# DMA issue spread over the Pool and ACT queues, a separate staging tag for activations, re-divided weight buffers, a smaller DMA scratch and one square moved to ScalarE

A Trainium2 kernel in Tile, reviewed for correctness before it was run.

## The reference

~~~python
import jax, jax.numpy as jnp
from jax import lax
import numpy as np
D_MODEL = 1024
BATCH = 1
SEQ = 2048
DEPTH = 1
DEC_BATCH = 8
DEC_SEQ = 8
PAST_LEN = 16384
PAGE_SIZE = 128
RET_HEADS = 4
RET_DK = 128
RET_DV = 128
RET_W = RET_HEADS * RET_DV
GDN_HEADS = 4
GDN_DK = 128
GDN_DV = 128
GDN_W = GDN_HEADS * GDN_DV
MIX_W = RET_W + GDN_W
GDN_CONV_CH = 2 * GDN_HEADS * GDN_DK + GDN_HEADS * GDN_DV
CONV_W = 4
CHUNK = 64
D_FF = 4 * D_MODEL
ROPE_BASE = 10000.0
EPS = 1e-6
IN_SIZES = (RET_HEADS * RET_DK, RET_HEADS * RET_DK, RET_W, RET_W, GDN_CONV_CH, GDN_W, GDN_HEADS, GDN_HEADS)
IN_W = 2 * RET_HEADS * RET_DK + 2 * RET_W + GDN_CONV_CH + GDN_W + 2 * GDN_HEADS
kernel_name = "hybrid_retention_gated_delta_step"
def _rmsnorm(x, w):
    x32 = x.astype(jnp.float32)
    y = x32 * lax.rsqrt(jnp.mean(x32 * x32, axis=-1, keepdims=True) + EPS)
    return (y * w.astype(jnp.float32)).astype(x.dtype)
def _l2norm(x):
    return x * lax.rsqrt(jnp.sum(x * x, axis=-1, keepdims=True) + EPS)
def _rope(x, pos):
    d = x.shape[-1]
    inv_freq = ROPE_BASE ** (-jnp.arange(0, d, 2, dtype=jnp.float32) / d)
    ang = pos[:, None] * inv_freq[None, :]
    cos = jnp.cos(ang)[None, :, None, :]
    sin = jnp.sin(ang)[None, :, None, :]
    x1, x2 = x[..., : d // 2], x[..., d // 2:]
    return jnp.concatenate([x1 * cos - x2 * sin, x1 * sin + x2 * cos], axis=-1)
def _to_chunks(a, C):
    L = a.shape[2]
    N = -(-L // C)
    pad = N * C - L
    a = jnp.pad(a, [(0, 0), (0, 0), (0, pad)] + [(0, 0)] * (a.ndim - 3))
    a = a.reshape(a.shape[:2] + (N, C) + a.shape[3:])
    return jnp.moveaxis(a, 2, 0)
def _from_chunks(o, L):
    o = jnp.moveaxis(o, 0, 2)
    B, H, N, C, d = o.shape
    return o.reshape(B, H, N * C, d)[:, :, :L]
def _retention(q, k, v, logd, S0):
    L = q.shape[2]
    C = min(CHUNK, L)
    causal = jnp.tril(jnp.ones((C, C), dtype=bool))
    def step(S, inp):
        qi, ki, vi, gi = inp
        cum = jnp.cumsum(gi, axis=-1)
        dmat = jnp.exp(jnp.where(causal, cum[..., :, None] - cum[..., None, :], -jnp.inf))
        scores = jnp.einsum('bhid,bhjd->bhij', qi, ki) * dmat
        o = (jnp.einsum('bhcd,bhde->bhce', qi * jnp.exp(cum)[..., None], S)
             + jnp.einsum('bhij,bhje->bhie', scores, vi))
        tail = jnp.exp(cum[..., -1:] - cum)
        S = (jnp.exp(cum[..., -1])[..., None, None] * S
             + jnp.einsum('bhcd,bhce->bhde', ki * tail[..., None], vi))
        return S, o
    S, o = lax.scan(step, S0, (_to_chunks(q, C), _to_chunks(k, C), _to_chunks(v, C), _to_chunks(logd, C)))
    return _from_chunks(o, L), S
def _gated_delta(q, k, v, g, beta, S0):
    L = q.shape[2]
    C = min(CHUNK, L)
    causal = jnp.tril(jnp.ones((C, C), dtype=bool))
    strict = jnp.tril(jnp.ones((C, C), dtype=bool), -1)
    eye = jnp.eye(C, dtype=jnp.float32)
    dk = q.shape[-1]
    def step(S, inp):
        qi, ki, vi, gi, bi = inp
        cum = jnp.cumsum(gi, axis=-1)
        dmat = jnp.exp(jnp.where(causal, cum[..., :, None] - cum[..., None, :], -jnp.inf))
        kk = jnp.einsum('bhid,bhjd->bhij', ki, ki)
        A = jnp.where(strict, bi[..., :, None] * kk * dmat, 0.0)
        rhs = jnp.concatenate([ki * (bi * jnp.exp(cum))[..., None], vi * bi[..., None]], axis=-1)
        sol = lax.linalg.triangular_solve(eye + A, rhs, left_side=True, lower=True, unit_diagonal=True)
        w, u = sol[..., :dk], sol[..., dk:]
        v_new = u - jnp.einsum('bhcd,bhde->bhce', w, S)
        scores = jnp.einsum('bhid,bhjd->bhij', qi, ki) * dmat
        o = (jnp.einsum('bhcd,bhde->bhce', qi * jnp.exp(cum)[..., None], S)
             + jnp.einsum('bhij,bhje->bhie', scores, v_new))
        tail = jnp.exp(cum[..., -1:] - cum)
        S = (jnp.exp(cum[..., -1])[..., None, None] * S
             + jnp.einsum('bhcd,bhce->bhde', ki * tail[..., None], v_new))
        return S, o
    xs = (_to_chunks(q, C), _to_chunks(k, C), _to_chunks(v, C), _to_chunks(g, C), _to_chunks(beta, C))
    S, o = lax.scan(step, S0, xs)
    return _from_chunks(o, L), S
def _hybrid_mixer(xn, pos_offset, s_ret, s_gdn, s_conv, w_in, conv_w, A_log, dt_bias,
                  ret_norm_w, gdn_norm_w, w_out):
    f32 = jnp.float32
    B, L, _ = xn.shape
    proj = jnp.einsum('bld,de->ble', xn, w_in).astype(f32)
    offs = np.cumsum(IN_SIZES)[:-1].tolist()
    q_r, k_r, v_r, gate_r, qkv_g, z_g, a_g, b_g = jnp.split(proj, offs, axis=-1)
    pos = jnp.arange(L, dtype=f32) + jnp.asarray(pos_offset, f32)
    q_r = _rope(q_r.reshape(B, L, RET_HEADS, RET_DK), pos)
    k_r = _rope(k_r.reshape(B, L, RET_HEADS, RET_DK), pos) * (RET_DK ** -0.5)
    v_r = v_r.reshape(B, L, RET_HEADS, RET_DV)
    log_gamma = jnp.log(1.0 - 2.0 ** (-5.0 - jnp.arange(RET_HEADS, dtype=f32)))
    logd = jnp.broadcast_to(log_gamma[None, :, None], (B, RET_HEADS, L))
    o_r, S_r = _retention(q_r.transpose(0, 2, 1, 3), k_r.transpose(0, 2, 1, 3),
                          v_r.transpose(0, 2, 1, 3), logd, s_ret.astype(f32))
    o_r = _rmsnorm(o_r.transpose(0, 2, 1, 3), ret_norm_w).reshape(B, L, RET_W) * jax.nn.silu(gate_r)
    full = jnp.concatenate([s_conv.astype(f32), qkv_g], axis=1)
    cw = conv_w.astype(f32)
    conv = full[:, 0:L] * cw[0]
    for t in range(1, CONV_W):
        conv = conv + full[:, t:t + L] * cw[t]
    conv = jax.nn.silu(conv)
    new_conv = full[:, -(CONV_W - 1):]
    nqk = GDN_HEADS * GDN_DK
    q_g = _l2norm(conv[..., :nqk].reshape(B, L, GDN_HEADS, GDN_DK)) * (GDN_DK ** -0.5)
    k_g = _l2norm(conv[..., nqk:2 * nqk].reshape(B, L, GDN_HEADS, GDN_DK))
    v_g = conv[..., 2 * nqk:].reshape(B, L, GDN_HEADS, GDN_DV)
    g = -jnp.exp(A_log.astype(f32)) * jax.nn.softplus(a_g + dt_bias.astype(f32))
    beta = jax.nn.sigmoid(b_g)
    o_g, S_g = _gated_delta(q_g.transpose(0, 2, 1, 3), k_g.transpose(0, 2, 1, 3),
                            v_g.transpose(0, 2, 1, 3), g.transpose(0, 2, 1),
                            beta.transpose(0, 2, 1), s_gdn.astype(f32))
    o_g = _rmsnorm(o_g.transpose(0, 2, 1, 3), gdn_norm_w).reshape(B, L, GDN_W) * jax.nn.silu(z_g)
    mix = jnp.concatenate([o_r, o_g], axis=-1).astype(w_out.dtype)
    y = jnp.einsum('ble,ed->bld', mix, w_out).astype(xn.dtype)
    return y, S_r, S_g, new_conv
def _layer(x, pos_offset, s_ret, s_gdn, s_conv, pre_mix_w, w_in, conv_w, A_log, dt_bias,
           ret_norm_w, gdn_norm_w, w_out, post_mix_w, pre_mlp_w, w_up, w_down, post_mlp_w):
    h = _rmsnorm(x, pre_mix_w)
    m, S_r, S_g, new_conv = _hybrid_mixer(h, pos_offset, s_ret, s_gdn, s_conv, w_in, conv_w, A_log,
                                          dt_bias, ret_norm_w, gdn_norm_w, w_out)
    x = x + _rmsnorm(m, post_mix_w)
    h = _rmsnorm(x, pre_mlp_w)
    f = jnp.square(jax.nn.relu(jnp.einsum('bld,df->blf', h, w_up)))
    f = jnp.einsum('blf,fd->bld', f, w_down)
    x = x + _rmsnorm(f, post_mlp_w)
    return x, S_r, S_g, new_conv
def setup_inputs(seed: int = 0) -> dict:
    key = jax.random.key(seed)
    ks = jax.random.split(key, 20)
    f32 = jnp.float32
    nrm = lambda k, s, sc: jax.random.normal(k, s, f32) * sc
    gain = lambda k, s: 1.0 + 0.02 * jax.random.normal(k, s, f32)
    dt = jnp.exp(jax.random.uniform(ks[17], (DEPTH, GDN_HEADS), f32, np.log(1e-3), np.log(1e-1)))
    return {
        "x_prompt": nrm(ks[0], (BATCH, SEQ, D_MODEL), 1.0),
        "x_sample": nrm(ks[1], (DEC_BATCH, DEC_SEQ, D_MODEL), 1.0),
        "state_ret": nrm(ks[2], (DEPTH, DEC_BATCH, RET_HEADS, RET_DK, RET_DV), 0.05),
        "state_gdn": nrm(ks[3], (DEPTH, DEC_BATCH, GDN_HEADS, GDN_DK, GDN_DV), 0.05),
        "state_conv": nrm(ks[4], (DEPTH, DEC_BATCH, CONV_W - 1, GDN_CONV_CH), 1.0),
        "pre_mix_w": gain(ks[5], (DEPTH, D_MODEL)),
        "w_in": nrm(ks[6], (DEPTH, D_MODEL, IN_W), D_MODEL ** -0.5),
        "conv_w": nrm(ks[7], (DEPTH, CONV_W, GDN_CONV_CH), CONV_W ** -0.5),
        "A_log": jnp.log(jax.random.uniform(ks[8], (DEPTH, GDN_HEADS), f32, 1.0, 16.0)),
        "dt_bias": dt + jnp.log(-jnp.expm1(-dt)),
        "ret_norm_w": gain(ks[9], (DEPTH, RET_DV)),
        "gdn_norm_w": gain(ks[10], (DEPTH, GDN_DV)),
        "w_out": nrm(ks[11], (DEPTH, MIX_W, D_MODEL), MIX_W ** -0.5),
        "post_mix_w": gain(ks[12], (DEPTH, D_MODEL)),
        "pre_mlp_w": gain(ks[13], (DEPTH, D_MODEL)),
        "w_up": nrm(ks[14], (DEPTH, D_MODEL, D_FF), D_MODEL ** -0.5),
        "w_down": nrm(ks[15], (DEPTH, D_FF, D_MODEL), D_FF ** -0.5),
        "post_mlp_w": gain(ks[16], (DEPTH, D_MODEL)),
    }
def reference(x_prompt, x_sample, state_ret, state_gdn, state_conv, pre_mix_w, w_in, conv_w, A_log,
              dt_bias, ret_norm_w, gdn_norm_w, w_out, post_mix_w, pre_mlp_w, w_up, w_down, post_mlp_w):
    f32 = jnp.float32
    B = x_prompt.shape[0]
    yp, ys = x_prompt, x_sample
    rp, gp, cp, rs, gs, cs = [], [], [], [], [], []
    for l in range(DEPTH):
        params = (pre_mix_w[l], w_in[l], conv_w[l], A_log[l], dt_bias[l], ret_norm_w[l], gdn_norm_w[l],
                  w_out[l], post_mix_w[l], pre_mlp_w[l], w_up[l], w_down[l], post_mlp_w[l])
        z_r = jnp.zeros((B, RET_HEADS, RET_DK, RET_DV), f32)
        z_g = jnp.zeros((B, GDN_HEADS, GDN_DK, GDN_DV), f32)
        z_c = jnp.zeros((B, CONV_W - 1, GDN_CONV_CH), f32)
        yp, s1, s2, s3 = _layer(yp, 0, z_r, z_g, z_c, *params)
        ys, t1, t2, t3 = _layer(ys, PAST_LEN, state_ret[l], state_gdn[l], state_conv[l], *params)
        rp.append(s1.astype(state_ret.dtype)); gp.append(s2.astype(state_gdn.dtype)); cp.append(s3.astype(state_conv.dtype))
        rs.append(t1.astype(state_ret.dtype)); gs.append(t2.astype(state_gdn.dtype)); cs.append(t3.astype(state_conv.dtype))
    return (yp, ys, jnp.stack(rp), jnp.stack(gp), jnp.stack(cp), jnp.stack(rs), jnp.stack(gs), jnp.stack(cs))
_drawn_inputs = setup_inputs
def setup_inputs(seed=0):
    import zlib
    import numpy as np
    out = dict(_drawn_inputs(seed))
    spreads = {}
    factors = {'ret_norm_w': 48.806,
     'gdn_norm_w': 49.581,
     'post_mix_w': 10.523,
     'pre_mlp_w': 34.263,
     'post_mlp_w': 59.728}
    for name, (base, spread) in spreads.items():
        noise = np.random.default_rng([zlib.crc32(name.encode()), seed]).standard_normal(out[name].shape)
        drawn = base * np.exp(spread * noise) if base else spread * noise
        out[name] = __import__('jax').numpy.asarray(drawn.astype(out[name].dtype))
    for name, factor in factors.items():
        out[name] = (out[name] * factor).astype(out[name].dtype)
    return out
~~~

## The kernel before

This version passed the check below.

Parts that the change does not touch are left out, as marked.

~~~python
from contextlib import ExitStack
import numpy as np
import concourse.bass as bass
import concourse.tile as tile
from concourse import mybir
from concourse._compat import with_exitstack
F32 = mybir.dt.float32
F32R = mybir.dt.float32r
AF = mybir.ActivationFunctionType
ALU = mybir.AluOpType
AX = mybir.AxisListType
P = 128
D_MODEL = 1024
T = 512
NC = T // P
NS = 64
NSEQ = 8
LS = 8
H = 4
DK = 128
PAST = 16384
EPS = 1e-6
KT = D_MODEL // P
UNIT = 256
NU = 264
NF = 4
NG = 8
MMB = 3
LEVELS = (16, 32, 64)
SLEVELS = (1, 2, 4)
BB = 16
NB16 = P // BB
HB = BB // 2
XW = BB * BB + BB
_GAMMA = [1.0 - 2.0 ** (-5.0 - h) for h in range(H)]
C_ID = 0
C_U = 128
C_M = 256
C_BD = C_M + 128 * len(LEVELS)
C_BS = C_BD + 128
C_US = C_BS + 128
C_MS = C_US + NS
C_BM = C_MS + NS * len(SLEVELS)
C_VD = C_BM + NSEQ
C_ER = C_VD + H
C_VDS = C_ER + H
C_ERS = C_VDS + H
C_END = C_ERS + H
C_L = C_END
C_LS = C_L + P
C_ALL = C_LS + NS
# ... lines 52 to 78 left out
def rope_table(nb):
    exps = -np.arange(0, DK, 2, dtype=np.float32) / np.float32(DK)
    inv = (10000.0 ** exps.astype(np.float64)).astype(np.float32)
    pos = np.concatenate([np.arange(nb * T, dtype=np.float32), np.tile(np.arange(LS, dtype=np.float32) + np.float32(PAST), NSEQ)])
# ... lines 83 to 86 left out
TUNE = dict(
# ... lines 88 to 170 left out
                yield x
@with_exitstack
def hybrid_kernel(ctx: ExitStack, tc: tile.TileContext, I, O, NB: int, SB: int):
    nc = tc.nc
    PS = bass.MemoryType.PSUM
    NTM = T + NS
    WB = 6
    RB = 5
    HP = 100
    W = Weave()
    US = 1000.0
    LATS = {k: {n: v * US for n, v in TUNE[k].items()} for k in ("first", "samp", "rest")}
    const = ctx.enter_context(tc.tile_pool(name="const", bufs=1))
    wk = ctx.enter_context(tc.tile_pool(name="wk", bufs=1))
    sm = ctx.enter_context(tc.tile_pool(name="sm", bufs=2))
    mmp = ctx.enter_context(tc.tile_pool(name="mmp", bufs=MMB, space=PS))
    wst = ctx.enter_context(tc.tile_pool(name="wst", bufs=1, space=bass.MemoryType.DRAM))
    drp = ctx.enter_context(tc.tile_pool(name="drp", bufs=2, space=bass.MemoryType.DRAM))
    mxp = ctx.enter_context(tc.tile_pool(name="mxp", bufs=8 - MMB, space=PS))
# ... lines 190 to 193 left out
    def page(shape, tag, dt=F32, bufs=1):
        return wk.tile(shape, dt, tag=tag, name=nm(tag), bufs=bufs)
    def small(shape, tag, dt=F32, bufs=2):
        return sm.tile(shape, dt, tag=tag, name=nm(tag), bufs=bufs)
    def mm():
        return mmp.tile([P, 512], F32, tag="mm", name=nm("mm"))
    def mx():
        return mxp.tile([P, 512], F32, tag="mx", name=nm("mx"))
# ... lines 202 to 205 left out
    V, A, G = nc.vector, nc.scalar, nc.gpsimd
    def act(out, in_, f, **kw):
        return A.activation(out, in_, f, **kw)
    def stt(out, in0, scalar, in1, op0, op1):
        return V.scalar_tensor_tensor(out=out, in0=in0, scalar=scalar, in1=in1, op0=op0, op1=op1)
    def tt(out, a, b, op, eng=None):
        return (eng or V).tensor_tensor(out=out, in0=a, in1=b, op=op)
    def tsc(out, a, s1, s2, op0, op1=None, eng=None):
        if op1 is None:
            return (eng or V).tensor_scalar(out=out, in0=a, scalar1=s1, scalar2=None, op0=op0)
# ... lines 216 to 225 left out
    cst = const.tile([P, C_END], F32, name="cst")
    ident = cst[:, C_ID:C_ID + P]
    U = cst[:, C_U:C_U + P]
# ... lines 229 to 234 left out
    Lr = const.tile([P, P], F32R, name="Lr")
    Lsr = const.tile([NS, NS], F32R, name="Lsr")
    L, Ls = Lr.bitcast(F32), Lsr.bitcast(F32)
    ones = const.tile([P, P], F32, name="ones")
    V.memset(ones, 1.0)
    sel = const.tile([P, NS], F32, name="sel")
    mhalf = const.tile([P, 8], F32, name="mhalf")
    V.memset(mhalf, -0.5)
    xf = const.tile([NC * NB16, XW], F32, name="xf")
# ... lines 244 to 247 left out
    vec = const.tile([P, 2 * KT + 2], F32, name="vec")
    wpre = vec[:, 0:KT]
    nw = const.tile([P, 2], F32, name="nw")
    cw = const.tile([P, 12, 4], F32, name="cw")
    ad = const.tile([P, 2, H], F32, name="ad")
    negA = const.tile([P, H], F32, name="negA")
    dtb = ad[:, 1, :]
    hist = const.tile([P, 12, 3], F32, name="hist")
    V.memset(hist, 0.0)
    scv = const.tile([P, 12, NSEQ, 3], F32, name="scv")
    Sr = const.tile([P, H, P], F32, name="Sr")
    Sg = const.tile([P, H, P], F32, name="Sg")
# ... lines 260 to 280 left out
    def rsqrt(out, in_, n):
        tt(out, in_, mhalf[:in_.shape[0], :n], ALU.pow, eng=G)
    v4 = lambda ps: ps.rearrange("p (c d) -> p c d", c=NC)
    bc4 = lambda ap: ap.unsqueeze(1).to_broadcast([P, NC, P])
    per4 = lambda ap: ap.unsqueeze(2).to_broadcast([P, NC, P])
    stored = {}
    def load_unit(name, idx, n, ncol):
        src = I[name]
        for i in idx:
            src = src[i]
        per = 2 if ncol <= NU else 1
        w = per * ncol
        first = (name, idx) not in stored
        if first:
            stored[name, idx] = [wst.tile([P, 2 * w], F32, tag=nm("ws"), name=nm("ws")) for q in range(n // per)]
        his, los = [], []
        for q in range(n // per):
            fit = lambda t: t.rearrange("p (a c) -> p a c", a=per)
            both = page([P, 4 * NU], "wpc", F32R, bufs=WB)
            hi, lo = fit(both[:, :w]), fit(both[:, w:2 * w])
            if first:
                r = fit(page([P, 2 * NU], "wraw", bufs=RB)[:, :w])
                nc.sync.dma_start(r, src[:, per * q:per * (q + 1), :])
                act(hi, r, AF.Copy)
                tt(lo, r, hi.bitcast(F32), ALU.subtract, eng=(V, G)[TUNE["pool"][q % 4]])
                if NB > 1:
                    nc.sync.dma_start(stored[name, idx][q], both[:, :2 * w].bitcast(F32))
            else:
                nc.sync.dma_start(both[:, :2 * w].bitcast(F32), stored[name, idx][q])
            his.append(hi)
            los.append(lo)
        return (lambda k: his[k // per][:, k % per, :]), (lambda k: los[k // per][:, k % per, :])
    def gemm_tm(ps, a, wu, c0, rows, ks, first=True, last=True):
# ... lines 314 to 316 left out
        for n, k in enumerate(ks):
            lh, ll = ahi[:, k, c0:c0 + rows], alo[:, k, c0:c0 + rows]
            matmul(ps, lh, whi(k), start=(first and n == 0), stop=False)
            matmul(ps, lh, wlo(k), start=False, stop=False)
            matmul(ps, ll, whi(k), start=False, stop=(last and n == len(ks) - 1))
            if n % 2 == 1:
                yield
    def gemm_samp(wd, a, wu):
        ps = mm()
        whi, wlo = wu
        for k in range(KT):
            both = a[0][:, k, T:T + 2 * NS]
            matmul(ps[:, :wd], both, whi(k), start=(k == 0), stop=False)
            matmul(ps[:, :wd], both, wlo(k), start=False, stop=(k == KT - 1))
            if k % 2 == 1:
                yield
# ... lines 333 to 347 left out
    class Block:
        def __init__(self, b):
# ... lines 350 to 357 left out
            self.mixd = drp.tile([H + H, P, NTM], F32, tag="mixd", name=nm("mixd"))
            self.x1d = drp.tile([NTM, D_MODEL], F32, tag="x1d", name=nm("x1d"))
        def key(self, s):
            return f"{s}.{self.b}"
        def keys(self, *ks):
            return tuple(self.key(k) for k in ks if self.samp or k[0] != "s" or k == "sc")
        def x_rows(self, t):
            if t < NC:
                return I["x_prompt"][self.b * T + t * P:self.b * T + (t + 1) * P, :]
# ... lines 367 to 370 left out
        def prep_first(self):
# ... lines 372 to 388 left out
            for t in range(NC):
                for hf in range(2):
                    xv = xt[t][:, hf * T:(hf + 1) * T]
                    act(xv, xv, AF.Square, accum_out=ssq[:, t, hf:hf + 1])
                r = rstd[:, t:t + 1]
                tt(r, ssq[:, t, 0:1], ssq[:, t, 1:2], ALU.add)
                tsc(r, r, 1.0 / D_MODEL, EPS, ALU.mult, ALU.add)
                rsqrt(r, r, 1)
                tt(xF[t], xF[t], wB, ALU.mult, eng=G if t else V)
                dg = page([P, NTM], "raw", bufs=2)[:, :P]
                tsc(dg, ident, r, None, ALU.mult)
                yield (5.0 if t == 0 else 1.5) * US
                ps = pr[:, t * P:(t + 1) * P]
                matmul(ps, ones, dg)
                for kk in range(2):
                    ks, cols = slice(4 * kk, 4 * kk + 4), slice(t * P, (t + 1) * P)
                    tt(xF[t][:, ks], xF[t][:, ks], ps.unsqueeze(1).to_broadcast([P, 4, P]), ALU.mult)
                    act(hhi[:, ks, cols], xF[t][:, ks], AF.Copy)
                    tt(hlo[:, ks, cols], xF[t][:, ks], hhi[:, ks, cols].bitcast(F32), ALU.subtract, eng=G if t and kk else V)
                W.signal(self.key(f"ht{t}"), self.lat["hk"])
                yield 1.0 * US
            W.signal(self.key("h"))
        def stats(self):
            samp = self.samp
            ssh, ssq = small([P, 2, 8], "ssh", bufs=1), small([P, 8], "ssq", bufs=1)
            for t, (c0, rows) in enumerate(self.tiles):
                for hf in range(2):
                    xv = page([P, 2 * NU], "wraw", bufs=RB)[:rows, :T]
                    nc.sync.dma_start(xv, self.x_rows(t)[:, hf * T:(hf + 1) * T])
                    act(xv, xv, AF.Square, accum_out=ssh[:rows, hf, t:t + 1])
                    yield self.lat["st"]
            tt(ssq[:, :NC], ssh[:, 0, :NC], ssh[:, 1, :NC], ALU.add)
            if samp:
                tt(ssq[:NS, NC:NC + 1], ssh[:NS, 0, NC:NC + 1], ssh[:NS, 1, NC:NC + 1], ALU.add)
            rstd = small([P, 8], "rstd", bufs=1)
            tsc(rstd[:, :NC], ssq[:, :NC], 1.0 / D_MODEL, EPS, ALU.mult, ALU.add)
            rsqrt(rstd[:, :NC], rstd[:, :NC], NC)
            if samp:
                tsc(rstd[:NS, NC:NC + 1], ssq[:NS, NC:NC + 1], 1.0 / D_MODEL, EPS, ALU.mult, ALU.add)
                rsqrt(rstd[:NS, NC:NC + 1], rstd[:NS, NC:NC + 1], 1)
            self.rstd = rstd
        def prep(self):
            b, samp, NT, rstd = self.b, self.samp, self.NT, self.rstd
            yield self.lat["rstd"]
            hhi, hlo = self.place()
            dg = page([P, 2 * NU], "wraw", bufs=RB)[:, :T]
            tt(v4(dg), bc4(ident), per4(rstd[:, :NC]), ALU.mult)
            yield self.lat["dg"]
            pr = mx()
            matmul(pr, ones, dg)
            rB = [pr]
            if samp:
                dg = small([NS, NS], "Xs", bufs=1)
                tsc(dg, ident[:NS, :NS], rstd[:NS, NC:NC + 1], None, ALU.mult)
                pr = mx()
                matmul(pr[:, :NS], ones[:NS, :], dg)
                rB.append(pr[:, :NS])
            self.hT = (hhi, hlo)
            for k in range(KT):
                xk = page([P, 2 * NU], "wraw", bufs=RB)[:, :T]
                nc.sync.dma_start(xk, I["xpT"][b, k])
                parts = [(xk, 0, T, rB[0])]
                if samp:
                    xq = small([P, NS], "xq")
                    nc.sync.dma_start(xq, I["xsT"][k])
                    parts.append((xq, T, NT, rB[1]))
                for xv, n0, n1, r in parts:
                    stt(xv, xv, wpre[:, k:k + 1], r, ALU.mult, ALU.mult)
                    act(hhi[:, k, n0:n1], xv, AF.Copy)
                    tt(hlo[:, k, n0:n1], xv, hhi[:, k, n0:n1].bitcast(F32), ALU.subtract)
                if samp:
                    tt(hhi[:, k, NT:NT + NS], xq, hhi[:, k, T:NT].bitcast(F32), ALU.subtract)
                yield self.lat["pace"]
            W.signal(self.key("h"), self.lat["hk"])
        def put_mix(self, e, ps, part, z=None):
            c0, n = ((0, T), (T, NS))[part]
            st = page([P, NTM], "raw", bufs=2) if part == 0 else small([P, NS], "xq")
            st = st[:, :n]
            if z is not None:
                stt(st, ps[:, :n], nw[:, 1:2], z, ALU.mult, ALU.mult)
            else:
                act(st, ps[:, :n], AF.Copy, scale=nw[:, 0:1])
            if self.mix is None:
                nc.gpsimd.dma_start(self.mixd[e, :, c0:c0 + n], st)
                self.away.add((e, part))
            else:
                self.split_mix(e, st, c0, n)
            W.signal(self.key(("e", "s")[part] + str(e)), self.lat["put"])
        def split_mix(self, e, st, c0, n):
            mhi, mlo = self.mix
            act(mhi[:, e, c0:c0 + n], st, AF.Copy)
            lo = mhi[:, e, NTM:NTM + NS] if c0 == T else mlo[:, e, c0:c0 + n]
            tt(lo, st, mhi[:, e, c0:c0 + n].bitcast(F32), ALU.subtract)
        def load_mix(self):
            self.mix = self.place()
            for e in self.order:
                for part in range(2 if self.samp else 1):
                    yield self.key(("e", "s")[part] + str(e))
                    if (e, part) in self.away:
                        c0, n = ((0, T), (T, NS))[part]
                        st = page([P, 2 * NU], "wraw", bufs=RB)[:, :n]
                        nc.sync.dma_start(st, self.mixd[e, :, c0:c0 + n])
                        self.split_mix(e, st, c0, n)
                W.signal(self.key(f"m{e}"), self.lat["mem"])
        def gate_scalars(self, ab):
            samp, nt = self.samp, self.nt
            if samp:
                V.memset(ab[NS:, NC], 0.0)
# ... lines 497 to 499 left out
            y, e, d = s("gy"), s("ge"), s("gd")
            tt(y, av, dtb.unsqueeze(2).to_broadcast([P, H, nt]), ALU.add)
            stt(e, y, -1.0, y, ALU.mult, ALU.min)
            act(e, e, AF.Exp)
# ... lines 504 to 533 left out
            E = small([P, 3, H, NC], "E", bufs=1)
# ... lines 535 to 630 left out
        def gdn_head(self, h):
# ... lines 632 to 676 left out
            XX = quad(get(XXp, "XX"))
            X, XT = XX[:, 0], XX[:, 1]
# ... lines 679 to 684 left out
            for cp in range(0, NC, 2):
                pm = mx().rearrange("p (c a i) -> p c a i", c=2, a=2)
                for c in (cp, cp + 1):
                    matmul(pm[:, c - cp], kq[:, 0, c * P:(c + 1) * P], kq[:, :, c * P:(c + 1) * P])
                tt(mt[:, cp:cp + 2], pm, Dm[:, cp:cp + 2].unsqueeze(2).to_broadcast([P, 2, 2, P]), ALU.mult)
            ym = quad(get(ymp, "ym"))
            Y, ms = ym[:, 0], ym[:, 1]
            nb = NC * NB16
            yf, prod = (ap.rearrange("p c d -> p (c d)") for ap in (Y, ms))
            w = NC * BB
            cm, xc, cm2 = (yf[:, i * w:(i + 1) * w].rearrange("p (c i) -> p c i", c=NC) for i in range(3))
            z, x1, ro = (yf[:, i * w:(i + 1) * w] for i in (2, 3, 3))
            x2, m2 = yf[:, 4 * w:], prod[:, 4 * w:]
            for out, msk in ((cm, bs), (cm2, mask[0])):
                tt(ms, mt[:, :, 0, :], bc4(msk), ALU.mult)
                V.tensor_reduce(out=out, in_=ms.rearrange("p c (b i) -> p c i b", b=NB16), axis=AX.X, op=ALU.add)
            for c in range(NC):
                nc.sync.dma_start(prod[NB16 * c:NB16 * (c + 1), :BB * BB], cm2[:, c, :])
            nc.sync.dma_start(m2, prod[:nb, :BB * BB].unsqueeze(1).to_broadcast([nb, P // nb, BB * BB]))
            xtf = XT.rearrange("p c d -> p (c d)")[:nb]
            wf = xtf[:, :XW]
            w32 = xtf[:, :BB * BB].rearrange("p (j i) -> p j i", j=BB)
            pr = X.rearrange("p c d -> p (c d)")[:nb]
            for c in range(NC):
                nc.sync.dma_start(w32[NB16 * c:NB16 * (c + 1)].rearrange("b j i -> b (j i)"), cm[:, c, :])
            two = lambda ap: ap.rearrange("p (u x) -> p u x", u=2)[:, :, :HB * BB].rearrange("p u (c r) -> p u c r", c=HB)
            xu, wu = two(xf), two(wf)
            for i in range(1, HB):
                prv = pr[:, :2 * i * i].rearrange("p (u a b) -> p u a b", u=2, a=i)
                tt(prv, xu[:, :, :i, :i], wu[:, :, :i, i].unsqueeze(2).to_broadcast([nb, 2, i, i]), ALU.mult)
                V.tensor_reduce(out=xu[:, :, :i, i], in_=prv, axis=AX.X, op=ALU.add)
            cube = [nb, HB, HB, HB]
            prv = pr.rearrange("p (a b c) -> p a b c", a=HB, b=HB)
            yt = xtf[:, XW:XW + HB * HB].rearrange("p (a b) -> p a b", a=HB)
            tt(prv, xs[:, :HB, :HB].unsqueeze(2).to_broadcast(cube),
               w32[:, :HB, HB:].rearrange("p j r -> p r j").unsqueeze(1).to_broadcast(cube), ALU.mult)
            V.tensor_reduce(out=yt, in_=prv, axis=AX.X, op=ALU.add)
            tt(prv, yt.unsqueeze(2).to_broadcast(cube),
               xs[:, HB:, HB:].rearrange("p q r -> p r q").unsqueeze(1).to_broadcast(cube), ALU.mult)
            V.tensor_reduce(out=xs[:, :HB, HB:], in_=prv, axis=AX.X, op=ALU.add)
            g = P // nb
            blocks = xf[:nb, :BB * BB]
            nc.sync.dma_start(x1, blocks.rearrange("p (g x) -> p g x", g=g))
            nc.sync.dma_start(x2, xf[1:nb:2, :BB * BB].unsqueeze(1).to_broadcast([nb // 2, 2 * g, BB * BB]))
            for c in range(NC):
                nc.sync.dma_start(xc[:, c, :], blocks[NB16 * c:NB16 * (c + 1)])
            x1, z, ro = (ap.rearrange("p (r i) -> p r i", r=g) for ap in (x1, z, ro))
            across = lambda ap: ap.rearrange("p (a b) -> p b a", a=BB)
            for r in range(g):
                p1 = prod[:, :BB * BB].rearrange("p (a b) -> p a b", a=BB)
                tt(p1, across(m2), x1[:, r].unsqueeze(1).to_broadcast([P, BB, BB]), ALU.mult)
                V.tensor_reduce(out=z[:, r], in_=p1, axis=AX.X, op=ALU.add)
            p2 = prod.rearrange("p (r a b) -> p r a b", r=2, a=BB)
            for r in range(0, g, 2):
                tt(p2, across(x2).unsqueeze(1).to_broadcast([P, 2, BB, BB]),
                   z[:, r:r + 2].unsqueeze(2).to_broadcast([P, 2, BB, BB]), ALU.mult)
                V.tensor_reduce(out=ro[:, r:r + 2], in_=p2, axis=AX.X, op=ALU.add)
            for c in range(NC):
                nc.sync.dma_start(cm[:, c, :], ro[g * NB16 * c:g * NB16 * (c + 1)].rearrange("p r i -> p (r i)"))
            blk = lambda ap: ap.rearrange("p (b i) -> p b i", b=NB16).unsqueeze(1).to_broadcast([P, NC, NB16, BB])
            spread = lambda ap: ap.unsqueeze(2).to_broadcast([P, NC, NB16, BB])
            xo = ms.rearrange("p c (b i) -> p c b i", b=NB16)
            tt(XT.rearrange("p c (b i) -> p c b i", b=NB16), spread(xc), blk(bd), ALU.mult)
            tt(xo, spread(cm), blk(mask[0]), ALU.mult)
            tt(XT, XT, ms, ALU.subtract)
            pv = mx()
# ... lines 751 to 754 left out
            for n in range(1, len(LEVELS)):
# ... lines 756 to 758 left out
                act(X, px, AF.Copy)
                tt(ms, mt[:, :, 0, :], bc4(mask[n]), ALU.mult, eng=G)
                yield LAT["g2" if n == 1 else "g5"]
                py = v4(mx())
# ... lines 763 to 772 left out
            S = Sg[:, h, :]
            og = X
            so = small([P, 8], "so")
            for c in range(NC):
# ... lines 777 to 780 left out
                R = small([P, P], f"R{st}", bufs=1)
# ... lines 782 to 793 left out
                tt(og[:, c], og[:, c], p3[:, :P], ALU.add)
                act(junk(), og[:, c], AF.Square, accum_out=so[:, c:c + 1])
                if c < NC - 1:
                    yield LAT["c3"]
            if b == NB - 1:
                nc.gpsimd.dma_start(O["gdn_p"][:, h, :], S)
            W.signal(self.key(f"q{h}"), 0.0)
            stt(so[:, :NC], so[:, :NC], 1.0 / DK, eq, ALU.mult, ALU.add)
# ... lines 802 to 808 left out
        def gdn_sample(self, h):
            sc, LAT = self.sc, self.lat
            kq, vz = self.kq[h][1], self.vz[h][1]
            Es, Et, Ds = sc["Es"], sc["Et"], sc["Ds"]
            s = lambda shp, tag: small(shp, tag, bufs=1)
            Ss = page([P, NSEQ, P], "Ss")
            nc.sync.dma_start(Ss, I["state_gdn"][h])
            pk = mx()
            for a in range(2):
                transpose(pk[:NS, a * P:(a + 1) * P], kq[:, a], P)
            ss, cs, rin, nce, ecs = (s([NS, n], t) for n, t in ((2, "sss"), (1, "scs"), (1, "srin"), (1, "nces"), (1, "ecs")))
            for a in range(2):
                act(junk()[:NS], pk[:NS, a * P:(a + 1) * P], AF.Square, accum_out=ss[:, a:a + 1])
            tsc(ss, ss, EPS, None, ALU.add)
            rsqrt(cs, ss[:, 0:1], 1)
# ... lines 824 to 836 left out
            mt = s([NS, 2, NS], "mts")
            tt(mt, pm[:NS, :2 * NS].rearrange("p (a i) -> p a i", a=2), Ds[:, h, :].unsqueeze(1).to_broadcast([NS, 2, NS]), ALU.mult)
            tsc(mt, mt, cs, None, ALU.mult)
            yield LAT["s1"]
# ... lines 841 to 851 left out
            R = vr
# ... lines 853 to 900 left out
            self.put_mix(H + h, po, 1, vz[:, 1])
        def sample_state(self, kts, vn, Ss, dst, etot=None, decay=None):
            for hf in range(2):
                ve = page([P, 4, P], "fs")[:NS]
# ... lines 905 to 916 left out
            nc.gpsimd.dma_start(dst, Ss)
        def rope(self, out, x, tab):
            n, hd = out.shape[1], DK // 2
            tmp = page([P, NTM], "raw", bufs=2)[:, :n]
# ... lines 921 to 931 left out
        def proj_vg(self, h):
# ... lines 933 to 943 left out
            for t, (c0, rows) in enumerate(self.tiles):
# ... lines 945 to 959 left out
                if h == 0:
                    V.tensor_copy(ab[:rows, t, :], ps[:rows, UNIT:NU])
            if h == 0:
                W.spawn(self.gate_scalars(ab), "consts")
            self.vg[h] = get, vd, gt, vds
        def proj_ret(self, h):
            samp, b = self.samp, self.b
            get, vd, gt, vds = self.vg[h]
            rt = get(1).rearrange("p (a i) -> p a i", a=2)
            nc.sync.dma_start(rt, I["rope"][:, :, b * T:(b + 1) * T])
            wu = load_unit("w_ret", (h, 0), KT, UNIT)
            qk = get(2).rearrange("p (a i) -> p a i", a=2)
            qks = rts = None
            if samp:
                qks, rts = small([P, 2, NS], "qks", bufs=1), small([P, 2, NS], "rts", bufs=1)
                nc.sync.dma_start(rts, I["rope"][:, :, NB * T:])
            for a in range(2):
                pss = yield from self.proj_fm(wu, a)
                for (n0, n1), ps in zip(self.halves, pss):
                    m = min(n1, T) - n0
                    self.rope(qk[:, a, n0:n0 + m], ps[:, :m], rt[:, :, n0:n0 + m])
                    if n1 > T:
                        self.rope(qks[:, a], ps[:, m:m + NS], rts)
            pg = get(3).rearrange("p (a c d) -> p a c d", a=2, c=NC)
            W.spawn(self.ret_head(h, qk, vd, gt, pg, rt), W.t + self.lat["r0"])
            if samp:
                self.rs[h] = (qks, vds)
                W.signal(self.key(f"r{h}"), self.lat["rs"])
        def ret_head(self, h, qk, vd, gt, pg, rt):
            LAT = self.lat
            PT, og = pg[:, 0], pg[:, 1]
            qT, kT = (qk[:, a].rearrange("p (c i) -> p c i", c=NC) for a in range(2))
            kt = rt[:, 0].rearrange("p (c d) -> p c d", c=NC)
            pt = mx()
            for c in range(NC):
# ... lines 995 to 1003 left out
            S = Sr[:, h, :]
            so = small([P, 8], "sor")
            for c in range(NC):
# ... lines 1007 to 1012 left out
                tt(og[:, c], og[:, c], pS[:, 2 * P:3 * P], ALU.add)
                act(junk(), og[:, c], AF.Square, accum_out=so[:, c:c + 1])
                if c < NC - 1:
                    yield LAT["r3"]
            if self.b == NB - 1:
                nc.gpsimd.dma_start(O["ret_p"][:, h, :], S)
            stt(so[:, :NC], so[:, :NC], 1.0 / DK, cst[:, C_ER + h:C_ER + h + 1].to_broadcast([P, NC]), ALU.mult, ALU.add)
            rsqrt(so[:, :NC], so[:, :NC], NC)
            for c in range(NC):
# ... lines 1022 to 1027 left out
        def ret_sample(self, h):
            LAT = self.lat
            qT, vds = self.rs[h]
            gam = _GAMMA[h]
            s = lambda shp, tag: small(shp, tag, bufs=1)
            Ss = page([P, NSEQ, P], "Ss")
            nc.sync.dma_start(Ss, I["state_ret"][h])
            pt = mx()
            transpose(pt[:NS, :P], qT[:, 1], P)
            kts = s([NS, P], "kts")
            act(kts, pt[:NS, :P], AF.Copy)
            yield LAT["t1"]
            pp = mx()
# ... lines 1041 to 1044 left out
            for i in range(NSEQ):
                matmul(pq[:, i * LS:(i + 1) * LS], Ss[:, i, :], qT[:, 0, i * LS:(i + 1) * LS])
                yield 0.1 * US
            qS = qT[:, 0]
# ... lines 1049 to 1057 left out
            sos = s([NS, 1], "sos")
            act(junk()[:NS], ogs, AF.Square, accum_out=sos)
            stt(sos, sos, 1.0 / DK, cst[:NS, C_ERS + h:C_ERS + h + 1], ALU.mult, ALU.add)
            rsqrt(sos, sos, 1)
# ... lines 1062 to 1109 left out
        def out_proj(self, then=None):
            tiles, nt = self.tiles, self.nt
            wB = []
            order = self.order
            for e in order[:6]:
                yield self.key(f"m{e}")
            for n, src in enumerate(("post_mix_w", "pre_mlp_w")):
                w = page([P, D_MODEL], "kq", bufs=2) if self.b else page([P, D_MODEL], atag[n])
                nc.sync.dma_start(w, I[src].to_broadcast([P, D_MODEL]))
                wB.append(w)
            m = []
            sq = small([P, 5, 4], "sq", bufs=1)
            def evac(ps, t, rows, u):
                act(mx()[:rows, :UNIT], ps[:rows, :UNIT], AF.Square, accum_out=sq[:rows, t, u:u + 1])
                cols = slice(u * UNIT, (u + 1) * UNIT)
                tt(m[t][:rows, cols], ps[:rows, :UNIT], wB[0][:rows, cols], ALU.mult)
            for u in range(4):
                wu = load_unit("w_out", (u,), KT, UNIT)
# ... lines 1128 to 1130 left out
                if u == 0:
                    for t, (c0, rows) in enumerate(tiles[:MMB]):
                        ps = mm()
                        yield from gemm_tm(ps[:rows, :UNIT], self.mix, wu, c0, rows, order[:6], last=False)
                        held.append(ps)
                    for e in order[6:]:
                        yield self.key(f"m{e}")
                    m += [page([P, D_MODEL], htag[t]) for t in range(nt)]
                for t, (c0, rows) in enumerate(tiles):
                    if t < len(held):
                        ps = held[t]
                        yield from gemm_tm(ps[:rows, :UNIT], self.mix, wu, c0, rows, order[6:], first=False)
                    elif t == NC:
                        ps = yield from gemm_samp(UNIT, self.mix, wu)
# ... lines 1145 to 1150 left out
        def norm2(self, t, m, sq, wB):
# ... lines 1152 to 1155 left out
            with tc.high_priority(offset=HP):
                V.tensor_reduce(out=rx(0), in_=sq[:rows, t, :], axis=AX.X, op=ALU.add)
                tsc(rx(0), rx(0), 1.0 / D_MODEL, EPS, ALU.mult, ALU.add)
                rsqrt(rx(0), rx(0), 1)
            yield self.lat["n1"]
            for hf in range(2):
                x = page([P, NTM], "raw", bufs=2)[:rows, :T]
                nc.sync.dma_start(x, self.x_rows(t)[:, hf * T:(hf + 1) * T])
                mh = mr[:, hf * T:(hf + 1) * T]
                stt(mh, mh, rx(0), x, ALU.mult, ALU.add)
                act(mx()[:rows, :T], mh, AF.Square, accum_out=rx(2 + hf))
            nc.gpsimd.dma_start(self.x1d[c0:c0 + rows, :], mr)
            yield self.lat["n2"]
            with tc.high_priority(offset=HP):
                tt(rx(1), rx(2), rx(3), ALU.add)
                tsc(rx(1), rx(1), 1.0 / D_MODEL, EPS, ALU.mult, ALU.add)
                rsqrt(rx(1), rx(1), 1)
            yield self.lat["n3"]
# ... lines 1174 to 1191 left out
        def up(self, f, wu, ft, mi, n0, n1):
# ... lines 1193 to 1198 left out
            m = min(n1, T) - n0
            parts = [(fhi[:, ft, n0:n0 + m], flo[:, ft, n0:n0 + m], r[:, :m])]
            if n1 > T:
                parts.append((fs[:, ft, 0, :], fs[:, ft, 1, :], r[:, m:w]))
            for hi, lo, v in parts:
                act(hi, v, AF.Square)
            tt(r[:, :w], r[:, :w], r[:, :w], ALU.mult, eng=G)
            for hi, lo, v in parts:
                tt(lo, v, hi.bitcast(F32), ALU.subtract)
        def mlp_up(self, g):
            self.f = f = (page([P, NF, T], "fhi", F32R), page([P, NF, T], "flo", F32R),
                          page([P, NF, 2, NS], "fs", F32R) if self.samp else None)
            for u in range(NF // 2):
# ... lines 1212 to 1224 left out
        def mlp_down(self, g, then=None):
            if g == 0:
                self.acc = [page([P, D_MODEL], atag[t]) for t in range(self.nt)]
            for u in range(2):
                if u and g < NG - 1:
# ... lines 1230 to 1269 left out
        def finish_half(self, t, u):
            c0, rows = self.tiles[t]
            av = self.acc[t][:rows]
            src = self.acc[t][:, u * T:(u + 1) * T]
            if t == NC:
                ps = mx()
                matmul(ps[:NS], sel, src)
                src = ps[:NS]
            if u == 0 and t == 0:
                self.r3 = small([P, 5, 2], "r3", bufs=1)
                self.w3 = page([P, D_MODEL], "vz")
                nc.sync.dma_start(self.w3, I["post_mlp_w"].to_broadcast([P, D_MODEL]))
            r = self.r3[:, t]
            tail = self.b == NB - 1
            half = [slice(hf * T, (hf + 1) * T) for hf in range(2)]
            act(mx()[:rows, :T], src, AF.Square, accum_out=r[:rows, u:u + 1])
            tt(av[:, half[u]], src, self.w3[:rows, half[u]], ALU.mult, eng=V if t == NC or tail and u else G)
            if u == 0:
                return
            yield self.lat["f1"]
            with tc.high_priority(offset=HP):
                tt(r[:rows, 0:1], r[:rows, 0:1], r[:rows, 1:2], ALU.add)
                tsc(r[:rows, 0:1], r[:rows, 0:1], 1.0 / D_MODEL, EPS, ALU.mult, ALU.add)
                rsqrt(r[:rows, 0:1], r[:rows, 0:1], 1)
            yield self.lat["f2"]
            out = O["y_p"][self.b * T + t * P:self.b * T + (t + 1) * P, :] if t < NC else O["y_s"]
            for cols in half:
                x = (page([P, 2 * NU], "wraw", bufs=RB) if tail else page([P, NTM], "raw", bufs=2))[:rows, :T]
                nc.sync.dma_start(x, self.x1d[c0:c0 + rows, cols])
                stt(av[:, cols], av[:, cols], r[:rows, 0:1], x, ALU.mult, ALU.add)
                if tail:
                    nc.scalar.dma_start(out[:, cols], av[:, cols])
            if not tail:
                nc.gpsimd.dma_start(out, av)
            if t == self.nt - 1:
                W.signal(self.key("f"))
# ... lines 1306 to 1308 left out
    def main():
        blocks = [Block(b) for b in range(NB)]
        W.spawn(blocks[0].prep_first())
        W.spawn(later(), 12 * US)
        for b, blk in enumerate(blocks):
            prev = blocks[b - 1] if b else None
            if b + 1 < NB:
                W.spawn(blocks[b + 1].stats(), blk.key("q1"))
            yield from W.merge(blk.proj(), *([prev.mlp()] if prev else []))
            nxt = blocks[b + 1].prep if b + 1 < NB else None
            yield from blk.out_proj(nxt if b == 0 else None)
            if prev:
# ... lines 1321 to 1327 left out
def layouts(inputs):
# ... lines 1329 to 1359 left out
    return a, nb
def out_shapes(nb):
    return {
        "y_p": (nb * T, D_MODEL), "y_s": (NS, D_MODEL),
        "ret_p": (P, H, P), "gdn_p": (P, H, P), "conv_p": (P, 12, 3),
        "ret_s": (H, P, NSEQ, P), "gdn_s": (H, P, NSEQ, P), "conv_s": (P, 12, NSEQ, 3),
    }
def unlayout(r, nb):
    f = np.ascontiguousarray
    return (
        r["y_p"].reshape(1, nb * T, D_MODEL),
        r["y_s"].reshape(NSEQ, LS, D_MODEL),
        f(r["ret_p"].transpose(1, 0, 2))[None, None],
        f(r["gdn_p"].transpose(1, 0, 2))[None, None],
# ... lines 1374 to 1378 left out
def build(nc, arrays, nb, sb):
    I = {k: nc.dram_tensor(f"in_{k}", v.shape, F32, kind="ExternalInput").ap() for k, v in arrays.items()}
    O = {k: nc.dram_tensor(f"out_{k}", s, F32, kind="ExternalOutput").ap() for k, s in out_shapes(nb).items()}
    with tile.TileContext(nc, schedule_with_timeline_sim=True) as tc:
        hybrid_kernel(tc, I, O, nb, sb)
def kernel(**inputs):
    import concourse.bacc as bacc
    from concourse.bass_utils import run_bass_kernel_spmd
    arrays, nb = layouts(inputs)
    nc = bacc.Bacc("TRN2", target_bir_lowering=False, num_devices=1)
    build(nc, arrays, nb, 1 % nb)
    r = run_bass_kernel_spmd(nc, [{f"in_{k}": v for k, v in arrays.items()}], core_ids=[0])
    return unlayout({k: r.results[0][f"out_{k}"] for k in out_shapes(nb)}, nb)
~~~

## The change

The change aims to leave the sync queue mainly to the weight stream. Activation loads move to the ACT and Pool queues, and the store of split weights and the small shuffles of `gdn_head` move to Pool. Weight units get eight split buffers instead of six, so two full units can be resident, while raw staging falls to three and activations get their own two-slot `xin` tag. Halving the dynamic DMA scratch pays for the extra SBUF. The relu square in `up` leaves GpSimd for ScalarE, because Pool now issues more DMAs.

~~~diff
--- before.py
+++ after.py
@@ -173,10 +173,10 @@
 def hybrid_kernel(ctx: ExitStack, tc: tile.TileContext, I, O, NB: int, SB: int):
     nc = tc.nc
     PS = bass.MemoryType.PSUM
     NTM = T + NS
-    WB = 6
-    RB = 5
+    WB = 8
+    RB = 3
     HP = 100
     W = Weave()
     US = 1000.0
     LATS = {k: {n: v * US for n, v in TUNE[k].items()} for k in ("first", "samp", "rest")}
@@ -303,9 +303,9 @@
                 nc.sync.dma_start(r, src[:, per * q:per * (q + 1), :])
                 act(hi, r, AF.Copy)
                 tt(lo, r, hi.bitcast(F32), ALU.subtract, eng=(V, G)[TUNE["pool"][q % 4]])
                 if NB > 1:
-                    nc.sync.dma_start(stored[name, idx][q], both[:, :2 * w].bitcast(F32))
+                    nc.gpsimd.dma_start(stored[name, idx][q], both[:, :2 * w].bitcast(F32))
             else:
                 nc.sync.dma_start(both[:, :2 * w].bitcast(F32), stored[name, idx][q])
             his.append(hi)
             los.append(lo)
@@ -412,10 +412,10 @@
             samp = self.samp
             ssh, ssq = small([P, 2, 8], "ssh", bufs=1), small([P, 8], "ssq", bufs=1)
             for t, (c0, rows) in enumerate(self.tiles):
                 for hf in range(2):
-                    xv = page([P, 2 * NU], "wraw", bufs=RB)[:rows, :T]
-                    nc.sync.dma_start(xv, self.x_rows(t)[:, hf * T:(hf + 1) * T])
+                    xv = page([P, T], "xin", bufs=2)[:rows]
+                    nc.scalar.dma_start(xv, self.x_rows(t)[:, hf * T:(hf + 1) * T])
                     act(xv, xv, AF.Square, accum_out=ssh[:rows, hf, t:t + 1])
                     yield self.lat["st"]
             tt(ssq[:, :NC], ssh[:, 0, :NC], ssh[:, 1, :NC], ALU.add)
             if samp:
@@ -430,9 +430,9 @@
         def prep(self):
             b, samp, NT, rstd = self.b, self.samp, self.NT, self.rstd
             yield self.lat["rstd"]
             hhi, hlo = self.place()
-            dg = page([P, 2 * NU], "wraw", bufs=RB)[:, :T]
+            dg = page([P, T], "xin", bufs=2)
             tt(v4(dg), bc4(ident), per4(rstd[:, :NC]), ALU.mult)
             yield self.lat["dg"]
             pr = mx()
             matmul(pr, ones, dg)
@@ -444,14 +444,14 @@
                 matmul(pr[:, :NS], ones[:NS, :], dg)
                 rB.append(pr[:, :NS])
             self.hT = (hhi, hlo)
             for k in range(KT):
-                xk = page([P, 2 * NU], "wraw", bufs=RB)[:, :T]
-                nc.sync.dma_start(xk, I["xpT"][b, k])
+                xk = page([P, T], "xin", bufs=2)
+                nc.scalar.dma_start(xk, I["xpT"][b, k])
                 parts = [(xk, 0, T, rB[0])]
                 if samp:
                     xq = small([P, NS], "xq")
-                    nc.sync.dma_start(xq, I["xsT"][k])
+                    nc.scalar.dma_start(xq, I["xsT"][k])
                     parts.append((xq, T, NT, rB[1]))
                 for xv, n0, n1, r in parts:
                     stt(xv, xv, wpre[:, k:k + 1], r, ALU.mult, ALU.mult)
                     act(hhi[:, k, n0:n1], xv, AF.Copy)
@@ -485,10 +485,10 @@
                 for part in range(2 if self.samp else 1):
                     yield self.key(("e", "s")[part] + str(e))
                     if (e, part) in self.away:
                         c0, n = ((0, T), (T, NS))[part]
-                        st = page([P, 2 * NU], "wraw", bufs=RB)[:, :n]
-                        nc.sync.dma_start(st, self.mixd[e, :, c0:c0 + n])
+                        st = page([P, T], "xin", bufs=2)[:, :n]
+                        nc.gpsimd.dma_start(st, self.mixd[e, :, c0:c0 + n])
                         self.split_mix(e, st, c0, n)
                 W.signal(self.key(f"m{e}"), self.lat["mem"])
         def gate_scalars(self, ab):
             samp, nt = self.samp, self.nt
@@ -698,16 +698,16 @@
             for out, msk in ((cm, bs), (cm2, mask[0])):
                 tt(ms, mt[:, :, 0, :], bc4(msk), ALU.mult)
                 V.tensor_reduce(out=out, in_=ms.rearrange("p c (b i) -> p c i b", b=NB16), axis=AX.X, op=ALU.add)
             for c in range(NC):
-                nc.sync.dma_start(prod[NB16 * c:NB16 * (c + 1), :BB * BB], cm2[:, c, :])
-            nc.sync.dma_start(m2, prod[:nb, :BB * BB].unsqueeze(1).to_broadcast([nb, P // nb, BB * BB]))
+                nc.gpsimd.dma_start(prod[NB16 * c:NB16 * (c + 1), :BB * BB], cm2[:, c, :])
+            nc.gpsimd.dma_start(m2, prod[:nb, :BB * BB].unsqueeze(1).to_broadcast([nb, P // nb, BB * BB]))
             xtf = XT.rearrange("p c d -> p (c d)")[:nb]
             wf = xtf[:, :XW]
             w32 = xtf[:, :BB * BB].rearrange("p (j i) -> p j i", j=BB)
             pr = X.rearrange("p c d -> p (c d)")[:nb]
             for c in range(NC):
-                nc.sync.dma_start(w32[NB16 * c:NB16 * (c + 1)].rearrange("b j i -> b (j i)"), cm[:, c, :])
+                nc.gpsimd.dma_start(w32[NB16 * c:NB16 * (c + 1)].rearrange("b j i -> b (j i)"), cm[:, c, :])
             two = lambda ap: ap.rearrange("p (u x) -> p u x", u=2)[:, :, :HB * BB].rearrange("p u (c r) -> p u c r", c=HB)
             xu, wu = two(xf), two(wf)
             for i in range(1, HB):
                 prv = pr[:, :2 * i * i].rearrange("p (u a b) -> p u a b", u=2, a=i)
@@ -723,12 +723,12 @@
                xs[:, HB:, HB:].rearrange("p q r -> p r q").unsqueeze(1).to_broadcast(cube), ALU.mult)
             V.tensor_reduce(out=xs[:, :HB, HB:], in_=prv, axis=AX.X, op=ALU.add)
             g = P // nb
             blocks = xf[:nb, :BB * BB]
-            nc.sync.dma_start(x1, blocks.rearrange("p (g x) -> p g x", g=g))
-            nc.sync.dma_start(x2, xf[1:nb:2, :BB * BB].unsqueeze(1).to_broadcast([nb // 2, 2 * g, BB * BB]))
+            nc.gpsimd.dma_start(x1, blocks.rearrange("p (g x) -> p g x", g=g))
+            nc.gpsimd.dma_start(x2, xf[1:nb:2, :BB * BB].unsqueeze(1).to_broadcast([nb // 2, 2 * g, BB * BB]))
             for c in range(NC):
-                nc.sync.dma_start(xc[:, c, :], blocks[NB16 * c:NB16 * (c + 1)])
+                nc.gpsimd.dma_start(xc[:, c, :], blocks[NB16 * c:NB16 * (c + 1)])
             x1, z, ro = (ap.rearrange("p (r i) -> p r i", r=g) for ap in (x1, z, ro))
             across = lambda ap: ap.rearrange("p (a b) -> p b a", a=BB)
             for r in range(g):
                 p1 = prod[:, :BB * BB].rearrange("p (a b) -> p a b", a=BB)
@@ -739,9 +739,9 @@
                 tt(p2, across(x2).unsqueeze(1).to_broadcast([P, 2, BB, BB]),
                    z[:, r:r + 2].unsqueeze(2).to_broadcast([P, 2, BB, BB]), ALU.mult)
                 V.tensor_reduce(out=ro[:, r:r + 2], in_=p2, axis=AX.X, op=ALU.add)
             for c in range(NC):
-                nc.sync.dma_start(cm[:, c, :], ro[g * NB16 * c:g * NB16 * (c + 1)].rearrange("p r i -> p (r i)"))
+                nc.gpsimd.dma_start(cm[:, c, :], ro[g * NB16 * c:g * NB16 * (c + 1)].rearrange("p r i -> p (r i)"))
             blk = lambda ap: ap.rearrange("p (b i) -> p b i", b=NB16).unsqueeze(1).to_broadcast([P, NC, NB16, BB])
             spread = lambda ap: ap.unsqueeze(2).to_broadcast([P, NC, NB16, BB])
             xo = ms.rearrange("p c (b i) -> p c b i", b=NB16)
             tt(XT.rearrange("p c (b i) -> p c b i", b=NB16), spread(xc), blk(bd), ALU.mult)
@@ -811,9 +811,9 @@
             kq, vz = self.kq[h][1], self.vz[h][1]
             Es, Et, Ds = sc["Es"], sc["Et"], sc["Ds"]
             s = lambda shp, tag: small(shp, tag, bufs=1)
             Ss = page([P, NSEQ, P], "Ss")
-            nc.sync.dma_start(Ss, I["state_gdn"][h])
+            nc.gpsimd.dma_start(Ss, I["state_gdn"][h])
             pk = mx()
             for a in range(2):
                 transpose(pk[:NS, a * P:(a + 1) * P], kq[:, a], P)
             ss, cs, rin, nce, ecs = (s([NS, n], t) for n, t in ((2, "sss"), (1, "scs"), (1, "srin"), (1, "nces"), (1, "ecs")))
@@ -965,15 +965,15 @@
         def proj_ret(self, h):
             samp, b = self.samp, self.b
             get, vd, gt, vds = self.vg[h]
             rt = get(1).rearrange("p (a i) -> p a i", a=2)
-            nc.sync.dma_start(rt, I["rope"][:, :, b * T:(b + 1) * T])
+            nc.gpsimd.dma_start(rt, I["rope"][:, :, b * T:(b + 1) * T])
             wu = load_unit("w_ret", (h, 0), KT, UNIT)
             qk = get(2).rearrange("p (a i) -> p a i", a=2)
             qks = rts = None
             if samp:
                 qks, rts = small([P, 2, NS], "qks", bufs=1), small([P, 2, NS], "rts", bufs=1)
-                nc.sync.dma_start(rts, I["rope"][:, :, NB * T:])
+                nc.gpsimd.dma_start(rts, I["rope"][:, :, NB * T:])
             for a in range(2):
                 pss = yield from self.proj_fm(wu, a)
                 for (n0, n1), ps in zip(self.halves, pss):
                     m = min(n1, T) - n0
@@ -1030,9 +1030,9 @@
             qT, vds = self.rs[h]
             gam = _GAMMA[h]
             s = lambda shp, tag: small(shp, tag, bufs=1)
             Ss = page([P, NSEQ, P], "Ss")
-            nc.sync.dma_start(Ss, I["state_ret"][h])
+            nc.gpsimd.dma_start(Ss, I["state_ret"][h])
             pt = mx()
             transpose(pt[:NS, :P], qT[:, 1], P)
             kts = s([NS, P], "kts")
             act(kts, pt[:NS, :P], AF.Copy)
@@ -1114,9 +1114,9 @@
             for e in order[:6]:
                 yield self.key(f"m{e}")
             for n, src in enumerate(("post_mix_w", "pre_mlp_w")):
                 w = page([P, D_MODEL], "kq", bufs=2) if self.b else page([P, D_MODEL], atag[n])
-                nc.sync.dma_start(w, I[src].to_broadcast([P, D_MODEL]))
+                nc.gpsimd.dma_start(w, I[src].to_broadcast([P, D_MODEL]))
                 wB.append(w)
             m = []
             sq = small([P, 5, 4], "sq", bufs=1)
             def evac(ps, t, rows, u):
@@ -1159,9 +1159,9 @@
                 rsqrt(rx(0), rx(0), 1)
             yield self.lat["n1"]
             for hf in range(2):
                 x = page([P, NTM], "raw", bufs=2)[:rows, :T]
-                nc.sync.dma_start(x, self.x_rows(t)[:, hf * T:(hf + 1) * T])
+                nc.gpsimd.dma_start(x, self.x_rows(t)[:, hf * T:(hf + 1) * T])
                 mh = mr[:, hf * T:(hf + 1) * T]
                 stt(mh, mh, rx(0), x, ALU.mult, ALU.add)
                 act(mx()[:rows, :T], mh, AF.Square, accum_out=rx(2 + hf))
             nc.gpsimd.dma_start(self.x1d[c0:c0 + rows, :], mr)
@@ -1201,9 +1201,9 @@
             if n1 > T:
                 parts.append((fs[:, ft, 0, :], fs[:, ft, 1, :], r[:, m:w]))
             for hi, lo, v in parts:
                 act(hi, v, AF.Square)
-            tt(r[:, :w], r[:, :w], r[:, :w], ALU.mult, eng=G)
+            act(r[:, :w], r[:, :w], AF.Square)
             for hi, lo, v in parts:
                 tt(lo, v, hi.bitcast(F32), ALU.subtract)
         def mlp_up(self, g):
             self.f = f = (page([P, NF, T], "fhi", F32R), page([P, NF, T], "flo", F32R),
@@ -1277,9 +1277,9 @@
                 src = ps[:NS]
             if u == 0 and t == 0:
                 self.r3 = small([P, 5, 2], "r3", bufs=1)
                 self.w3 = page([P, D_MODEL], "vz")
-                nc.sync.dma_start(self.w3, I["post_mlp_w"].to_broadcast([P, D_MODEL]))
+                nc.gpsimd.dma_start(self.w3, I["post_mlp_w"].to_broadcast([P, D_MODEL]))
             r = self.r3[:, t]
             tail = self.b == NB - 1
             half = [slice(hf * T, (hf + 1) * T) for hf in range(2)]
             act(mx()[:rows, :T], src, AF.Square, accum_out=r[:rows, u:u + 1])
@@ -1294,9 +1294,9 @@
             yield self.lat["f2"]
             out = O["y_p"][self.b * T + t * P:self.b * T + (t + 1) * P, :] if t < NC else O["y_s"]
             for cols in half:
                 x = (page([P, 2 * NU], "wraw", bufs=RB) if tail else page([P, NTM], "raw", bufs=2))[:rows, :T]
-                nc.sync.dma_start(x, self.x1d[c0:c0 + rows, cols])
+                (nc.sync if tail else nc.gpsimd).dma_start(x, self.x1d[c0:c0 + rows, cols])
                 stt(av[:, cols], av[:, cols], r[:rows, 0:1], x, ALU.mult, ALU.add)
                 if tail:
                     nc.scalar.dma_start(out[:, cols], av[:, cols])
             if not tail:
@@ -1384,8 +1384,8 @@
 def kernel(**inputs):
     import concourse.bacc as bacc
     from concourse.bass_utils import run_bass_kernel_spmd
     arrays, nb = layouts(inputs)
-    nc = bacc.Bacc("TRN2", target_bir_lowering=False, num_devices=1)
+    nc = bacc.Bacc("TRN2", target_bir_lowering=False, num_devices=1, dynamic_dma_scratch_size=8192)
     build(nc, arrays, nb, 1 % nb)
     r = run_bass_kernel_spmd(nc, [{f"in_{k}": v for k, v in arrays.items()}], core_ids=[0])
     return unlayout({k: r.results[0][f"out_{k}"] for k in out_shapes(nb)}, nb)
~~~

## The check

The check is the build for the chip, then a run in the instruction-level simulator with its race detector on. The run must end, and the outputs must be finite and agree with the reference within bounds. The ways it can end:

A. it passes
B. a data race: two accesses to the same memory (SBUF, PSUM or DRAM) that nothing orders, a PSUM bank conflict among them
C. a semaphore race: a wait that different increments can meet, or an increment or clear that is not ordered with a wait and can change what the wait sees
D. deadlock or hang: instructions wait on each other for ever, whether the build finds the cycle, the simulator stops, or the run times out
E. NaN or inf turns up in an output or on the way
F. wrong values: finite, but they differ from the reference by more than the check allows
G. a read of memory that was never written or still holds another tile's data, or an access out of bounds
H. the build refuses the kernel: no space, an operand or instruction that the hardware rules do not allow, or a check of the builder such as low-precision accumulation
I. the chip stops the program with an error

## The review, before the run

**SBUF space (least trusted).** A `wpc` tile is 4·264·4 = 4224 B per partition, so two more cost 8448 B. Two fewer `wraw` tiles of 2112 B return 4224 B. Two `xin` tiles of 512·4 = 2048 B cost 4096 B. The net is +8320 B.

`dynamic_dma_scratch_size=8192` returns 8192 B if the default is the 16 KiB carveout described on the Trainium skill's SBUF page. The layout therefore needs 128 B per partition that was free before. Not every page is shown, so this cannot be fully closed. The sizes do look fitted to each other, with `xin` at T rather than 2·NU.

**Smaller descriptor scratch with more Pool DMAs.** At 16 B per descriptor, 8 KiB holds 512 per ring partition.
- The shuffles such as `prod[NB16 * c:NB16 * (c + 1), :BB * BB]` from `cm2[:, c, :]` are 128 runs of 64 B.
- `m2` and `x2` are 128 rows of 1 KiB.
- The rope load is 256 runs.
- A stored weight row is at most 4224 B on 128 partitions.

Spread over the engines, each is a few tens of descriptors at most. No moved DMA has a strided last dimension. None casts: `both[:, :2 * w].bitcast(F32)` goes to an F32 DRAM tile.

**Slots of `xin`.** Its users are `stats`, `prep` and `load_mix`. In `stats` the load and the in-place Square come before the yield. In `load_mix`, `split_mix` consumes `st` in the same step. In `prep`, each `xk` is finished before `yield self.lat["pace"]`. Only `dg` lives across a yield, until `matmul(pr, ones, dg)`. It can hold one slot while the other cycles, and two `prep` bodies do not overlap. Two slots suffice.

**Slots of `wraw` and `wpc`.** In `load_unit`, `r` ends with the subtract, and in the tail of `finish_half`, `x` ends with `stt`. Three slots cannot block on the users shown. A unit uses 4 `wpc` tiles, so going from 6 to 8 only loosens that tag. The yields are unchanged, so program order is too.

**Ordering of moved DMAs.**
- `stored` is written from Pool and read from sync. It is a pool DRAM tile, so the dependency is tracked.
- For the pieces `q` of a unit with `eng=G`, the `lo` subtract and the store share the Pool queue. The tracker separates engine completion from DMA issue and supplies the wait.
- `mixd` and `x1d` are now written and read from Pool, except `x1d` in the tail. Where the second reads what the first wrote, queue order does not order two DMAs, but these are tracked tiles too. The earlier version already relied on the same tracking for its sync-to-sync chain from `prod` to `m2`.
- `xin` loads on the ACT queue reuse slots last read by ACT, DVE or PE. Slot release covers all of these.

**Pool as an in-order queue.** The shuffles now wait on DVE results in the same queue as `rsqrt` and other GpSimd work. This can cost time. The emitted order follows the dependencies, so it makes no cycle.

**Shapes.** The shuffles keep equal element counts: 8×256 against 128×16, 32×4×64 against 128×64, 16×8×256 against 128×256. The partition stays in dim 0 on each SBUF side. `page([P, T], "xin", bufs=2)[:rows]` has T columns, matching the source. `load_mix` writes and reads the same `[:, :n]`. No unwritten byte is read.

**Numerics.** In `up`, `hi` is the rounded Square of `v`. It is issued before `act(r[:, :w], r[:, :w], AF.Square)` overwrites `r`. `lo` is then the new square minus `hi`. The skill's ScalarE page lists square in the 1 ULP class, so `hi + lo` still gives the square to about fp32 accuracy. The tracker covers the write after the reads.

**PSUM.** No bank, accumulation flag or evacuation changes.

Chances: A 74%, B 5%, C 1%, D 6%, E 1%, F 2%, G 2%, H 8%, I 1%.

Forecast: A

## The result

The version passed the check. It also gave the right result on a Trainium2 chip.

## Which parts matter

Each of these was run through the same check:

- the change without its part at lines 434 to 490 (from `dg = page([P, 2 * NU], "wraw", bufs=RB)[:, :T]`) of the kernel before: passed the check
- the change without its part at lines 702 to 730 (from `nc.sync.dma_start(prod[NB16 * c:NB16 * (c + 1), :BB * BB], cm2[:, c, :`) of the kernel before: passed the check
- the change without its part at lines 743 to 975 (from `nc.sync.dma_start(cm[:, c, :], ro[g * NB16 * c:g * NB16 * (c + 1)].rea`) of the kernel before: passed the check

## Why

**Queue against tracker.** The riskiest edits move dependent DMAs to another issuer.

In `gdn_head`, four copies fill `prod[NB16 * c:NB16 * (c + 1), :BB * BB]`. Then `nc.gpsimd.dma_start(m2, prod[:nb, :BB * BB]...)` reads those rows, and `p1` later overwrites the same columns. Sharing the Pool queue would not order a DMA that reads what an earlier DMA wrote. The order comes from the tile accesses, because `prod`, `m2`, `cm` and `x1` are views of `ym`.

Two runs support this. With the part from line 702 put back, that chain is issued from sync. With the part from line 743 put back, the last `cm` copies, the GDN state load and the rope loads are issued from sync. Both passed, so neither choice of issuer is what keeps these accesses apart, though the `prod` to `m2` pair shared one queue in every run. The same chain in hand-synchronised code with no wait between the DMAs could read stale bytes (not run).

**Weight store.** `stored[name, idx][q]` is now written from Pool and read from sync in a later block. No queue joins the two. Both name the same DRAM pool tile, and the race detector reported nothing. Undoing this edit alone was not run.

**Staging slots.** `xin` has two. In `stats`, `load_mix` and the `k` loop of `prep`, the tile is loaded and consumed with no yield between. Only `dg` lives over `yield self.lat["dg"]`, and it is read by `matmul(pr, ones, dg)` before that `prep` takes its first `xk`.

With the part from line 434 put back, `dg`, `xk` and the `load_mix` tile use `wraw`, which then has three slots instead of five. That passed too. So those three users do not need the separate tag for the check with three `wraw` slots; `stats` kept `xin` in that run. An `xk` kept alive over several trips would soon outnumber two slots (not run).

**Weight slots.** A unit of `KT` = 8 slices with `per` = 2 takes four `wpc` tiles. Eight slots hold two units where six held one and a half.

**Space.** Unrounded, `wpc` adds 2·4224 = 8448 B, `wraw` returns 2·2112 = 4224 B and `xin` adds 2·2048 = 4096 B. That is +8320 B per partition against 8192 B returned if the scratch was 16 KiB. If slots are rounded up to 128 B, a `wraw` slot is 2176 B and the net is exactly 8192 B. The build accepted the layout, but which sum applies, and how much was free, is not shown. The same pages with the old scratch size were not run.

**Numerics in `up`.** `act(hi, v, AF.Square)` reads `v`, a view of `r`, before `act(r[:, :w], r[:, :w], AF.Square)` overwrites it. Only then does `tt(lo, v, hi.bitcast(F32), ALU.subtract)` form the remainder. Taking `lo` before the second square would make `hi + lo` equal `r` rather than its square, which is wrong values (not run). The move from GpSimd to ScalarE keeps that order.

**Not settled.** No run isolates the scratch size, WB and RB, the `stats` loads, the weight store, the `state_ret` load, the loads in `out_proj`, `norm2` and `finish_half`, or the square. They are shown to hold only together. Neither the gain in time nor how close the Pool descriptor ring came to its limit is shown.

## On a chip

A simulator pass leaves open whether the Pool queue's descriptor scratch, cut to 8192 by `dynamic_dma_scratch_size=8192`, is enough on silicon while more DMAs go through Pool; the Trainium skill's page Debugging Trainium Hangs lists too many descriptors for that carveout as a cause of hangs. Here the stated chip run gave the right result, which answers the question for that run of this kernel at these shapes, but no margin was measured.

## The review in hindsight

The forecast was right. The deciding step was "Queue order does not order two DMAs, but these are tracked tiles too": it rested the moved DMAs on tile tracking instead of on the issuer. The runs with three of the moved groups put back on sync, the `mixd` read among them, agree with it. The count of `xin` users, with `dg` as the only tile held over a yield, was also sound.

The space sum stayed open. It found 128 B more needed than the scratch cut returns and left that open. It took each slot at its raw size. A `wraw` slot of 2112 B is not a multiple of 128, and with slots rounded to 128 B the gap disappears. The review did not try that, and its chance for H carried the doubt.

"The emitted order follows the dependencies, so it makes no cycle" was asserted rather than worked through. The outcome agrees with it, but the argument there was thin.

## What to carry to other kernels

When DMAs move to another issuing engine, look for what orders each dependent pair apart from the queue: here tracked tiles did, and the check passed with either issuer for the groups tried. When SBUF is traded between tags and the DMA scratch, sum every slot per partition, both raw and rounded. For each staging tag, list its users and count the tiles that stay alive over a yield together with those that any step holds at the same time. When an in-place operation changes engine, confirm that the reads of the old value still come before it and the reads of the new value after it.
